# A change to a kernel

A Trainium2 kernel in Tile. Each change is traced through the code before it is run; then its result is given, and at the end why.

## The inputs

From the reference program:

~~~python
D_MODEL = 1024
BATCH = 1
SEQ = 512
DEPTH = 1
MEM_LEN = 256
POOL_WINDOWS = (2, 4, 8, 16)
POOL_GROUPS = 4
POOL_GROUP_DIM = D_MODEL // 8
POOL_DIM = POOL_GROUPS * POOL_GROUP_DIM
MLA_HEADS = 8
QK_NOPE_DIM = 128
QK_ROPE_DIM = 64
V_HEAD_DIM = 128
Q_LORA_RANK = 384
KV_LORA_RANK = 256
MLA_V_DIM = MLA_HEADS * V_HEAD_DIM
ROPE_THETA = 10000.0
Q_BLOCK = 128
XATTN_HEADS = 4
XATTN_HEAD_DIM = 128
XATTN_DIM = XATTN_HEADS * XATTN_HEAD_DIM
N_BRANCHES = 3
IN_SPLIT_SIZES = (POOL_DIM, Q_LORA_RANK, KV_LORA_RANK, QK_ROPE_DIM, XATTN_DIM, N_BRANCHES * D_MODEL)
D_IN = sum(IN_SPLIT_SIZES)
N_GROUPS = 4
EXPERTS_PER_GROUP = 8
N_EXPERTS = N_GROUPS * EXPERTS_PER_GROUP
TOP_K = 2
D_EXPERT = D_MODEL // 4
MOE_BLOCK = 128
RMS_EPS = 1e-6
NEG_INF = -1e30
kernel_name = "hybrid_pool_mla_memxattn_hmoe"
~~~

The reference program's inputs, by name, type and shape:

~~~text
x: float32 [1, 512, 1024]
mem: float32 [1, 256, 1024]
positions: int32 [1, 512]
mix_norm_g: float32 [1, 1024]
w_in: float32 [1, 1024, 4800]
gate_b: float32 [1, 3, 1024]
q_norm_g: float32 [1, 384]
w_uq: float32 [1, 384, 1536]
kv_norm_g: float32 [1, 256]
w_uk: float32 [1, 256, 1024]
w_uv: float32 [1, 256, 1024]
pool_w: float32 [1, 4, 128, 128]
pool_scale: float32 [1, 512]
mem_norm_g: float32 [1, 1024]
w_mem_kv: float32 [1, 1024, 1024]
w_br_pool: float32 [1, 512, 1024]
w_br_mla: float32 [1, 1024, 1024]
w_br_mem: float32 [1, 512, 1024]
w_out: float32 [1, 1024, 1024]
ffn_norm_g: float32 [1, 1024]
w_router_group: float32 [1, 1024, 4]
b_router_group: float32 [1, 4]
w_router_expert: float32 [1, 1024, 32]
b_router_expert: float32 [1, 32]
w_gate_e: float32 [1, 32, 1024, 256]
w_up_e: float32 [1, 32, 1024, 256]
w_down_e: float32 [1, 32, 256, 1024]
final_norm_g: float32 [1024]
~~~

## The kernel

This version passes the check below. Parts that the changes do not touch are left out, as marked.

~~~python
from contextlib import ExitStack
import numpy as np
import concourse.bass as bass
import concourse.tile as tile
from concourse import mybir
from concourse._compat import with_exitstack
F32 = mybir.dt.float32
F32R = mybir.dt.float32r
BF16 = mybir.dt.bfloat16
I32 = mybir.dt.int32
AF = mybir.ActivationFunctionType
OP = mybir.AluOpType
AX = mybir.AxisListType.X
PSUM = bass.MemoryType.PSUM
DRAM = bass.MemoryType.DRAM
T = 512
D = 1024
MEM = 256
KD = 8
HEADS = 8
XHEADS = 4
WINDOWS = (2, 4, 8, 16)
NG = 4
EPG = 8
NE = 32
DE = 256
CAP = 64
EPS = 1e-6
NEG = -1e30
C_IDENT, C_ONES, C_IOTA1, C_TOKS, C_IO4, C_IO32 = 0, 128, 256, 320, 448, 452
C_TOKID, C_TILE, C_INVF, C_SGN, C_CNT, C_END = 484, 488, 492, 493, 494, 558
B_IDENT, B_ONES, B_MASK, B_TRI = 0, 128, 256, 384
P_MIX, P_MEM, P_Q, P_KV, P_PS, P_GB, P_FFN, P_END = 0, 8, 16, 19, 21, 25, 49, 57
@with_exitstack
def trunk_and_moe(ctx, tc, a, out):
    nc = tc.nc
    v, s, g, pe = nc.vector, nc.scalar, nc.gpsimd, nc.tensor
    def pool(name, **kw):
        return tc.tile_pool(name=name, bufs=1, reuse_waits="tile", **kw)
    opened = []
    class Scope:
        def __init__(self, name, **kw):
            self.cm = pool(name, **kw)
            self.p = self.cm.__enter__()
            opened.append(self)
        def close(self):
            self.cm.__exit__(None, None, None)
            opened.remove(self)
    cst = Scope("cst").p
# ... lines 50 to 53 left out
    UA = UAs.p
    ACs = Scope("ac")
    AC = ACs.p
    UBs = Scope("ub")
    UB = UBs.p
# ... lines 59 to 62 left out
    PA = PAs.p
    n = [0]
    def nm(b):
        n[0] += 1
        return f"{b}{n[0]}"
    def at(dt=F32, shape=(128, 512)):
        return UA.tile(list(shape), dt, tag="u", name=nm("u"), bufs=8)
    def bt(dt=F32, shape=(128, 512)):
        return UB.tile(list(shape), dt, tag="u", name=nm("u"), bufs=5)
    def wt(tag, dt=F32R):
        return G2.tile([128, 1024], dt, tag=tag, name=nm(tag), bufs=3)
    def box():
        c = [W0.tile([128, 2, T], F32R, tag="e0", name=nm("box"), bufs=6) for _ in range(6)]
        return [x[:, i] for x in c for i in range(2)]
    def act(dt=F32):
        return AC.tile([128, 512], dt, tag="a", name=nm("a"), bufs=8)
    def gt(dt=F32, shape=(128, 512)):
        return G1.tile(list(shape), dt, tag="g", name=nm("g"), bufs=36)
    def mt(dt=F32, shape=(128, 512)):
        return G2.tile(list(shape), dt, tag="m", name=nm("m"), bufs=6)
    def rt(dt=F32, shape=(128, 1024)):
        return UA.tile(list(shape), dt, tag="r", name=nm("r"), bufs=3)
    def bank(p, tag, bufs, shape=(128, 512)):
        return p.tile(list(shape), F32, tag=tag, name=nm(tag), bufs=bufs)
    def mmb():
        return bank(PA, "mm", 4)
    K = cst.tile([128, C_END], F32, name="K")
    PR = cst.tile([128, P_END], F32, name="PR")
    KB = cst.tile([128, 512], BF16, name="KB")
    ident = K[:, C_IDENT:C_IDENT + 128]
    ones = K[:, C_ONES:C_ONES + 128]
    eps = cst.tile([128, 1], F32, name="eps")
    wr = cst.tile([128, KD, 36], F32, name="wr")
    brb = cst.tile([128, 36], F32, name="brb")
    sync = nc.sync
    def sub_lo(lo, x, hi, eng):
        eng.tensor_tensor(lo, x, hi.bitcast(F32), op=OP.subtract)
    def split(hi, lo, x, eng=None, scale=None):
        if scale is None:
            s.copy(hi, x)
            sub_lo(lo, x, hi, eng or v)
        else:
            s.activation(hi, x, AF.Copy, scale=scale)
            v.scalar_tensor_tensor(lo, x, scale, hi.bitcast(F32), op0=OP.mult, op1=OP.subtract)
    def rsqrt(dst, ms, inv):
        s.activation(dst, ms, AF.Sqrt, bias=eps[:, 0:1], scale=inv)
        v.reciprocal(dst, dst)
    GORDER = [(1, d) for d in range(KD)] + [(2, 0)] + [(0, d) for d in range(KD)] + [(2, d) for d in range(1, KD)]
# ... lines 111 to 126 left out
    LD = 3
    class Stream:
        raw, done, at = {}, {}, 0
        nload = nsplit = 0
        def load(self, upto):
            while self.nload < min(upto, len(chunks)):
                name, i, cols = chunks[self.nload]
                r = rt()
                sync.dma_start(r[:, :cols], a[name][i][:, :cols])
                self.raw[self.nload] = r
                self.nload += 1
        def split(self, upto):
            while self.nsplit < min(upto, len(chunks)):
                c = self.nsplit
                self.load(c + 1)
                cols = chunks[c][2]
                r = self.raw.pop(c)
                hi, lo = wt("wh"), wt("wl")
                name = chunks[c][0]
                on_v = name == "w_o" or c < 3
                s.copy(hi[:, :cols], r[:, :cols])
                sub_lo(lo[:, :cols], r[:, :cols], hi[:, :cols], v if on_v else g)
                self.done[c] = (hi, lo)
                self.nsplit += 1
        def use(self, name, i, ahead=2):
            c = self.at
            assert chunks[c][:2] == (name, i), (chunks[c], name, i)
            self.at += 1
            self.split(c + 1 + ahead)
            self.load(self.nsplit + LD)
            return self.done.pop(c)
    WS = Stream()
    def mm3(ps, terms, start=True, stop=True):
        m = len(terms)
        for i, (lh, ll, rh, rl) in enumerate(terms):
            pe.matmul(ps, lhsT=lh, rhs=rh, start=start and i == 0, stop=False)
            pe.matmul(ps, lhsT=lh, rhs=rl, start=False, stop=False)
        for i, (lh, ll, rh, rl) in enumerate(terms):
            pe.matmul(ps, lhsT=ll, rhs=rh, start=False, stop=stop and i == m - 1)
    def kterms(w, rhs, n=KD, base=0):
        return [(w[0][:, (base + k) * 128:(base + k + 1) * 128], w[1][:, (base + k) * 128:(base + k + 1) * 128], rhs[k][0], rhs[k][1])
                for k in range(n)]
    late = []
    def defer(n, f):
        late.append([n, f])
    def tick():
        for e in late:
            e[0] -= 1
        for e in [e for e in late if e[0] <= 0]:
            late.remove(e)
            e[1]()
    order = tc.manual_schedule()
# ... lines 179 to 184 left out
    def warm_up(n):
        for i in range(n):
            pe.matmul(wps, lhsT=wz[:, 0:128], rhs=wz, start=True, stop=True)
# ... lines 188 to 190 left out
    Q = [slice(256 * j, 256 * j + 256) for j in range(4)]
# ... lines 192 to 200 left out
    xs = [(xbox[2 * k], xbox[2 * k + 1]) if k < 6 else (bt(F32R), bt(F32R)) for k in range(KD)]
# ... lines 202 to 223 left out
    def unit(name, i, rhs):
        w = WS.use(name, i)
        ps = mmb()
        mm3(ps, kterms(w, rhs))
        tick()
        return ps
    def inproj(c):
        return unit("w_in", c, xs)
    def scaled(ps, alloc, eng=None):
        z = alloc()
        v.tensor_tensor(z, ps, rx, op=OP.mult)
        return z
    def squared(z):
        q = gt()
        s.activation(q, z, AF.Square)
        return q
    def latent_norm(sq):
        ps = mmb()
        for i, q in enumerate(sq):
            pe.matmul(ps, lhsT=ones, rhs=q, start=i == 0, stop=i == len(sq) - 1)
        r = gt()
        rsqrt(r, ps, 1.0 / (128 * len(sq)))
        return r
    def latent_end(z, r, gcol, res):
        v.scalar_tensor_tensor(z, z, PR[:, gcol:gcol + 1], r, op0=OP.mult, op1=OP.mult)
        h, l = gt(F32R), gt(F32R)
        split(h, l, z, g)
        res.append((h, l))
    ms = []
    macc = [None]
    def mem_prep(k2):
        mr = mrs[k2]
        h, l = at(F32R, (128, 2, MEM)), at(F32R, (128, 2, MEM))
        for j in range(2):
            split(h[:, j], l[:, j], mr[:, j], scale=PR[:, P_MEM + 2 * k2 + j:P_MEM + 2 * k2 + j + 1])
            ms.append((h[:, j], l[:, j]))
        sq = gt()
        s.activation(sq, mr.rearrange("p a b -> p (a b)"), AF.Square)
        if macc[0] is None:
            macc[0] = sq
        else:
            v.tensor_tensor(macc[0], macc[0], sq, op=OP.add)
# ... lines 266 to 283 left out
    ps = mmb()
    pe.matmul(ps, lhsT=ones, rhs=acc, start=True, stop=True)
# ... lines 286 to 318 left out
    rmp = cst.tile([128, 2], F32, name="rmp")
# ... lines 320 to 350 left out
            def mix():
                ps = mmb()
                sl = slice(gi * 128, (gi + 1) * 128)
                mm3(ps, [(pw[0][:, sl], pw[1][:, sl], h, l)])
                yh, yl = gt(F32R), gt(F32R)
                def keep():
                    split(yh, yl, ps, scale=PR[:, P_PS + gi:P_PS + gi + 1])
                    yp[gi] = (yh, yl)
                defer(1, keep)
# ... lines 360 to 364 left out
    def softmax(S, w):
        st4 = cst.tile([128, 4], F32, tag="st4", name=nm("st4"), bufs=6)
        v.reduce_max(st4[:, 0:1], S[:, :w], axis=AX, negate=True)
        P = mt()
        s.activation(P[:, :w], S[:, :w], AF.Exp, bias=st4[:, 0:1], accum_out=st4[:, 1:2])
        def finish():
            v.reciprocal(st4[:, 2:3], st4[:, 1:2])
            v.tensor_scalar(P[:, :w], P[:, :w], st4[:, 2:3], None, op0=OP.mult)
        return P, finish
    def ptile():
        return UB.tile([128, 1664], F32R, tag="pt", name=nm("pt"), bufs=2)
    gates = [[None] * KD for _ in range(3)]
    gext = []
    def gate_alloc(b, d):
        if b == 1:
            return act()
        if b == 0:
            return at()
        if d == 0:
            return bt()
        if d <= 5:
            return gt()
        if not gext:
            gext.append(ptile())
        return gext[0][:, (d - 6) * 512:(d - 5) * 512].bitcast(F32)
# ... lines 390 to 413 left out
    GU = gate_units()
    def fill():
        next(GU, None)
        tick()
# ... lines 418 to 422 left out
        ps = mmb()
# ... lines 424 to 442 left out
        split(h, l, vps[j], scale=rmp[:, j:j + 1])
# ... lines 444 to 449 left out
        split(h, l, z, scale=128.0 ** -0.5)
        xq.append((h, l))
    ym = []
    for h_ in range(XHEADS):
# ... lines 454 to 456 left out
        for i in range(4):
            S = bank(PA, "s", 2)
# ... lines 459 to 475 left out
        ps = mmb()
        hs = slice(h_ * 128, (h_ + 1) * 128)
# ... lines 478 to 483 left out
    TWO_PI = 2.0 * np.pi
# ... lines 485 to 487 left out
    MAGIC = 12582912.0
    PI_LO = 3.1415925
    def table(quarter):
        t, m = gt(), mt()
        v.tensor_scalar(m, ang, 1.0 / TWO_PI, 0.25 * quarter, op0=OP.mult, op1=OP.add)
        v.tensor_scalar(m, m, MAGIC, -MAGIC, op0=OP.add, op1=OP.add)
        v.scalar_tensor_tensor(t, m, -c1, ang, op0=OP.mult, op1=OP.add)
        v.scalar_tensor_tensor(t, m, -c2, t, op0=OP.mult, op1=OP.add)
        v.scalar_tensor_tensor(t, m, -c3, t, op0=OP.mult, op1=OP.add)
        v.tensor_scalar(t, t, float(np.pi / 2) * quarter, PI_LO, op0=OP.add, op1=OP.min)
        v.tensor_scalar(t, t, -PI_LO, None, op0=OP.max)
        return t
    def swap(src):
        b = mt()
        for q in range(4):
            o = (q ^ 1) * 32
            s.copy(b[q * 32:(q + 1) * 32], src[o:o + 32])
        return b
# ... lines 506 to 519 left out
    for _ in GU:
# ... lines 521 to 525 left out
    scale = 192.0 ** -0.5
    Q2, V, QK, PT, yb = {}, {}, {}, {}, [None] * HEADS
    def proj_r(p):
        w = WS.use("w_r_", p)
        ps = mmb()
        mm3(ps, kterms(w, cq, 3))
        x, b = mt(), swap(ps)
        v.tensor_tensor(x, ps, cos, op=OP.mult)
# ... lines 534 to 536 left out
        def rest():
            A, B = Q2[p]
            s.activation(A[0:64], x[0:64], AF.Copy, scale=scale)
            s.activation(B[64:128], x[64:128], AF.Copy, scale=scale)
            v.scalar_tensor_tensor(A[64:128], x[0:64], scale, A[0:64].bitcast(F32), op0=OP.mult, op1=OP.subtract)
            v.scalar_tensor_tensor(B[0:64], x[64:128], scale, B[64:128].bitcast(F32), op0=OP.mult, op1=OP.subtract)
# ... lines 543 to 559 left out
    NP = NE // 2
    W = {e: [None] * 12 for e in range(NE)}
    pieces = []
    for p in range(NP):
        first = [(2 * p + b, c) for c in (0, 2) for b in range(2)]
        before = [(2 * p - 2 + b, c) for c in (8, 10) for b in range(2)] if p else []
        pieces += before + first if p == NP - 1 else first + before
        pieces += [(2 * p + b, c) for c in (4, 6) for b in range(2)]
    pieces += [(NE - 2 + b, c) for c in (8, 10) for b in range(2)]
    RING = 40
    ring = {"loaded": 0, "used": 0}
    def place(i):
        j = i % RING
        if j < 24:
            p, q, b = (W0, "e0", 6) if j < 6 else (W1, "e1", 18)
            t = p.tile([128, 2, T], F32, tag=q, name=nm("e"), bufs=b)
        elif j < 33:
            t = (rt() if j in (24, 27, 28) else wt("wl" if j >= 30 else "wh", F32)).rearrange("p (a b) -> p a b", b=T)
        elif j < 36:
            return [mt(), mt()]
        else:
            if j == 36:
                ring["ac"] = W1.tile([128, 8, T], F32, tag="ac", name=nm("ac"), bufs=1)
            t = ring["ac"][:, 2 * (j - 36):2 * (j - 36) + 2]
        return [t]
    def load_piece(i):
        e, c = pieces[i]
        ts = place(i)
        n_ = 2 // len(ts)
        for t in ts:
            if len(ts) == 2:
                t = t.unsqueeze(1)
            sync.dma_start(t, a["w_e"][e, :, c * T:(c + n_) * T].rearrange("p (k f) -> p k f", f=T))
            W[e][c:c + n_] = [t[:, j] for j in range(n_)]
            c += n_
    def load(upto):
        while ring["loaded"] < min(upto, len(pieces)):
            i = ring["loaded"]
            if i % RING == RING - 4 and upto < min(i + 4, len(pieces)):
                return
            if not RING - 4 <= i < RING:
                load_piece(i)
            ring["loaded"] += 1
    def used(n_):
        ring["used"] += n_
        load(ring["used"] + RING)
    def proj_v(p, half, w):
        if half == 0:
            V[p] = []
        ps = mmb().rearrange("p (a b) -> p a b", a=2)
        for i in range(2):
            ts_ = slice((2 * half + i) * 128, (2 * half + i + 1) * 128)
            mm3(ps[:, i], [(ckv[k][0][:, ts_], ckv[k][1][:, ts_], w[0][:, k * 256:(k + 1) * 256], w[1][:, k * 256:(k + 1) * 256])
                           for k in range(2)])
        if p % 2:
            h, l = bt(F32R), bt(F32R)
        else:
            h, l = hbox[8 + 2 * half], hbox[9 + 2 * half]
        h, l = (e.rearrange("p (a b) -> p a b", a=2) for e in (h, l))
        split(h, l, ps)
        V[p] += [(h[:, 0], l[:, 0]), (h[:, 1], l[:, 1])]
    def proj_q(h_, part):
        if part == 0:
            QK[h_] = [WS.use("w_qk", h_, 1 if h_ % 2 else 2), mmb()]
        w, ps = QK[h_][:2]
        mm3(ps, kterms(w, cq, 3)[part:part + 1], start=part == 0, stop=part == 2)
        if part == 2:
            qh, ql = hbox[4 * (h_ % 2)], hbox[4 * (h_ % 2) + 1]
            split(qh, ql, ps, scale=scale)
            QK[h_] = [qh, ql, w]
    def proj_k(h_):
        w = QK[h_].pop()
        ps = mmb()
        mm3(ps, kterms(w, ckv, 2, 3))
        kh, kl_ = hbox[4 * (h_ % 2) + 2], hbox[4 * (h_ % 2) + 3]
        split(kh, kl_, ps)
        QK[h_] += [kh, kl_]
    def scores(h_, i):
        qh, ql, kh, kl_ = QK[h_]
        A = Q2[h_ // 2][h_ % 2]
        w = (i + 1) * 128
        qs = slice(i * 128, w)
        S = bank(PA, "s", 2)
# ... lines 643 to 646 left out
        P, fin = softmax(S, w)
        PT[h_, i] = P
        defer(1, fin)
    def trans(h_, i):
        P = PT.pop((h_, i))
        if i == 3:
            PT[h_] = (ptile(), ptile())
        ph, pl = PT[h_]
        tp = bank(PA, "tp", 2, (128, 4, 128))
        for j in range(i + 1):
            pe.transpose(tp[:, j], P[:, j * 128:(j + 1) * 128], ident)
        split(score_blocks(ph, i), score_blocks(pl, i), tp[:, :i + 1])
    def mix_v(h_):
        ph, pl = PT.pop(h_)
        vv = V[h_ // 2]
        ps = mmb()
        hs = slice((h_ % 2) * 128, (h_ % 2) * 128 + 128)
        for n_, (vi, p) in enumerate(((0, ph), (1, ph), (0, pl))):
            for j in range(4):
                pe.matmul(ps[:, j * 128:], lhsT=vv[j][vi][:, hs], rhs=p[:, 512 * j:512 * j + T - j * 128],
                          start=n_ == 0 and j == 0, stop=n_ == 2 and j == 3)
        h, l = gt(F32R), gt(F32R)
        split(h, l, ps)
        yb[h_] = (h, l)
# ... lines 671 to 679 left out
    bl = {}
    def lat(d, ks, stop=False):
        if d not in bl:
            bl[d] = (WS.use("w_bl", d, 0 if d < 3 else 2), mmb())
        w, ps = bl[d]
        tm = [(w[0][:, k * 128:(k + 1) * 128], w[1][:, k * 128:(k + 1) * 128], yb[k][0], yb[k][1]) for k in ks]
        mm3(ps, tm, start=ks[0] == 0, stop=stop)
    SEQ = "S3 Q0 Q1 S2 t0 Q2 K S1 T3 PV T2 V S0 T1".split()
# ... lines 688 to 736 left out
    def merge(d):
        ps = bl[d][1]
        t = mt()
        v.tensor_tensor(t, ps, gates[1][d], op=OP.mult)
        v.tensor_tensor(t, t, part[d], op=OP.add)
        gates[1][d] = part[d] = None
        h, l = act(F32R), at(F32R)
        split(h, l, t, v if d == KD - 1 else g)
        merged.append((h, l))
# ... lines 746 to 751 left out
        lat(d, list(range(KD)), stop=True)
        merge(d)
    G1s.close()
    W1 = Scope("w1", side="right").p
    xd = dram.tile([T, D], F32, name="xd")
    xo = dram.tile([T, D], F32, name="xo")
# ... lines 758 to 761 left out
        w, ps = bl[d]
# ... lines 763 to 773 left out
    def logits(d, xr):
        for t in range(4):
            pe.matmul(lgs[:, t, 0:36], lhsT=xr[:, t * 128:(t + 1) * 128], rhs=wr[:, d], start=d == 0, stop=d == KD - 1)
    def warm(n):
        ps = bank(PB, "mm", 2)
        for i in range(n):
            pe.matmul(ps, lhsT=KB[:, 0:128], rhs=KB, start=True, stop=True)
    def row_sums(sq):
        st = bank(PB, "mm", 2, (128, 4))
        for t in range(4):
            pe.matmul(st[:, t:t + 1], lhsT=sq[:, t * 128:(t + 1) * 128], rhs=ones[:, 0:1], start=True, stop=True)
        return st
    def turn_x(d, xr):
        tp = bank(PB, "tr", 2, (128, 4, 128))
        for t in range(4):
            pe.transpose(tp[:, t], xr[:, t * 128:(t + 1) * 128], ident)
        return tp
    def keep_x(d, tp):
        s.copy(ACC[:, :, d], tp)
    def put_x(x, k, eng):
        for t in range(4):
            eng.dma_start(x[t * 128:(t + 1) * 128, k * 128:(k + 4) * 128], ACC[:, t, k:k + 4].rearrange("p a b -> p (a b)"))
    bl.clear()
    def row_major():
        return W1.tile([128, 8, T], F32, tag="ac", name=nm("ACC"), bufs=1).rearrange("p (t a) b -> p t (a b)", t=4).rearrange("p t (a b) -> p t a b", b=128)
    ACC = row_major()
    PAs.close()
    PBs = Scope("pb", space=PSUM)
    PB = PBs.p
# ... lines 803 to 805 left out
    XB = W1.tile([128, 3, T], F32, name="XB")
    def load_x(d):
        if d < KD:
            xrs.append(XB[:, d % 3])
            sync.dma_start(xrs[d], a["xT"][:, d])
    load_x(0)
    for d in range(KD):
# ... lines 813 to 827 left out
        if d == KD - 2:
            msq = cst.tile([128, 4], F32, name="msq")
# ... lines 830 to 850 left out
    r2 = cst.tile([128, 4], F32, name="r2")
# ... lines 852 to 859 left out
    def ct2(dt=F32):
        return C2.tile([128, 1024], dt, tag="y", name=nm("y"), bufs=3)
    XG = [ct2(), XB[:, 0:2].rearrange("p a b -> p (a b)")]
# ... lines 863 to 865 left out
    L = R1[:, :, 0:36]
    v.tensor_tensor(L, lgs[:, :, 0:36], r2.unsqueeze(2).broadcast_to([128, 4, 36]), op=OP.mult)
    v.tensor_tensor(L, L, brb.unsqueeze(1).broadcast_to([128, 4, 36]), op=OP.add)
    sm = sm[:, 0:64].rearrange("p (a b) -> p a b", b=4)
    def bc(x, *shape):
        while len(x.shape) < len(shape):
            x = x.unsqueeze(len(x.shape))
        return x.broadcast_to(list(shape))
    def row(c, w):
        return K[:, c:c + w].unsqueeze(1).broadcast_to([128, 4, w])
    def first_max(dst, x, tmp, mx, ix, c, w, op=OP.is_equal):
        v.tensor_reduce(mx, x, axis=AX, op=OP.max)
        v.tensor_tensor(tmp, x, bc(mx, 128, 4, w), op=OP.is_equal)
        v.scalar_tensor_tensor(tmp, tmp, -100.0, row(c, w), op0=OP.mult, op1=OP.add)
        v.tensor_reduce(ix, tmp, axis=AX, op=OP.min)
        v.tensor_tensor(dst, tmp, bc(ix, 128, 4, w), op=op)
# ... lines 882 to 900 left out
    tokr = cst.tile([128, 4, 2], F32R, name="tokr")
    g.tensor_copy(tokr, bc(K[:, C_TOKID:C_TOKID + 4], 128, 4, 2))
    Ab = cst.tile([128, 4, NE], BF16, name="Ab")
    v.tensor_tensor(Ab, A1, A2, op=OP.add)
    cps = bank(PB, "mm", 2, (128, 4, 32))
    for t in range(4):
        for j in range(t):
            pe.matmul(cps[:, t], lhsT=KB[:, B_ONES:B_ONES + 128], rhs=Ab[:, j], start=j == 0, stop=False)
        pe.matmul(cps[:, t], lhsT=KB[:, B_TRI:B_TRI + 128], rhs=Ab[:, t], start=t == 0, stop=True)
    warm(5)
    code = cst.tile([128, 4, NE], F32, name="code")
    v.scalar_tensor_tensor(code, cps, 1.0, Ab, op0=OP.add, op1=OP.mult)
    PBs.close()
    PC = Scope("pc", space=PSUM).p
    iota = K[:, C_IOTA1:C_IOTA1 + CAP].unsqueeze(1).unsqueeze(1)
    toks = K[:, C_TOKS:C_TOKS + 128].unsqueeze(1).broadcast_to([128, 4, 128])
    HALF = (slice(0, CAP), slice(CAP, 2 * CAP))
    def ut(shape, dt=F32):
        return at(dt, shape)
    class Pair:
        def __init__(self, p, cd, inf, wts=None):
            self.cd, self.inf, self.wts, self.xe = cd, inf, wts, []
            self.XG = XG[p % 2]
        def onehot(self):
            self.P = ut((128, 4, 128), F32R) if self is PP[2] else C2.tile([128, 4, 128], F32R, tag="P", name=nm("P"), bufs=2)
            v.tensor_tensor(self.P.rearrange("p t (a b) -> p t a b", b=CAP), iota.broadcast_to([128, 4, 2, CAP]),
                            self.cd.unsqueeze(3).broadcast_to([128, 4, 2, CAP]), op=OP.is_equal)
        def by_slot(self, x, w):
            ips = bank(PC, "at", 1, (128, w))
            for t in range(4):
                pe.matmul(ips, lhsT=self.P[:, t], rhs=x[:, t], start=t == 0, stop=t == 3)
            return ips
        def place(self, tok):
            self.ix = cst.tile([128, 1], I32, tag="ix", name=nm("ix"), bufs=6)
            v.tensor_scalar(self.ix, tok, float(T), None, op0=OP.add)
            return self.ix
        def fetch(self, tok):
            ix = self.place(tok)
            g.indirect_dma_start(out=self.XG, out_offset=None, in_=xd[:, :], in_offset=bass.IndirectOffsetOnAxis(ap=ix[:, :1], axis=0),
                                 bounds_check=T - 1, oob_is_err=False)
        def pick_x(self, k):
            if k % 4 == 0:
                self.xps = bank(PC, "xe", 2, (128, 4, 128))
                self.xe.append(ut((128, 4, 128)))
            for t in range(4):
                pe.matmul(self.xps[:, k % 4], lhsT=ACC[:, t, k], rhs=self.P[:, t].bitcast(F32), start=t == 0, stop=t == 3)
            s.activation(self.xe[-1][:, k % 4], self.xps[:, k % 4], AF.Copy, scale=PR[:, P_FFN + k:P_FFN + k + 1])
        def turn_x(self, c):
            ps = bank(PC, "xe", 2, (128, 4, 128))
            for j in range(4):
                k = 4 * c + j
                pe.transpose(ps[:, j], self.XG[:, k * 128:(k + 1) * 128], ident)
            x = ut((128, 4, 128))
            for j in range(4):
                k = P_FFN + 4 * c + j
                s.activation(x[:, j], ps[:, j], AF.Copy, scale=PR[:, k:k + 1])
            self.xe.append(x)
        def info(self):
            ips = self.by_slot(self.inf, 8)
            it = cst.tile([128, 10], F32, tag="it", name=nm("it"), bufs=5)
            v.tensor_copy(it[:, 0:8], ips)
            v.tensor_tensor(it[:, 8:9], it[:, 4:5], it[:, 5:6], op=OP.add)
            for b, r in enumerate(HALF):
                v.tensor_tensor(it[r, 9:10], it[r, b:b + 1], it[r, b + 2:b + 3], op=OP.add)
            self.it, self.rs, self.wt = it, it[:, 8:9], it[:, 9:10]
        def up(self, k):
            if k == 0:
                self.gu = bank(PC, "gu", 2)
            gu = self.gu
            for b, r in enumerate(HALF):
                pe.matmul(gu[r], lhsT=self.xe[k // 4][:, k % 4, r], rhs=self.wts[b][k], start=k == 0, stop=k == KD - 1)
            if k == KD - 1:
                self.a = ut((128, 512))
                s.activation(self.a[:, 0:256], gu[:, 0:256], AF.Silu, scale=self.rs)
                v.scalar_tensor_tensor(self.a[:, 0:256], gu[:, 256:512], self.rs, self.a[:, 0:256], op0=OP.mult, op1=OP.mult)
        def turn(self):
            tp = bank(PC, "at", 1, (128, 2, 128))
            for j in range(2):
                pe.transpose(tp[:, j], self.a[:, j * 128:(j + 1) * 128], ident)
            self.aT = self.a[:, 256:512].rearrange("p (a b) -> p a b", a=2)
            s.copy(self.aT, tp)
        def down(self, xs=None):
            y = ct2()
            for hf in range(2):
                hs = slice(hf * 512, (hf + 1) * 512)
                ps = self.down_half(hf)
                if hf:
                    v.tensor_scalar(y[:, hs], ps, self.wt, None, op0=OP.mult)
                else:
                    s.activation(y[:, hs], ps, AF.Copy, scale=self.wt)
                if xs is not None:
                    v.scalar_tensor_tensor(xs[:, hs], ps, self.wt, xs[:, hs], op0=OP.mult, op1=OP.add)
            g.indirect_dma_start(out=xo[:, :], out_offset=bass.IndirectOffsetOnAxis(ap=self.ix[:, :1], axis=0), in_=y, in_offset=None,
                                 bounds_check=T - 1, oob_is_err=False, compute_op=OP.add)
        def down_half(self, hf):
            y = bank(PC, "y", 2)
            for k in range(2):
                for b, r in enumerate(HALF):
                    pe.matmul(y[r], lhsT=self.aT[:, k, r], rhs=self.wts[b][8 + 2 * k + hf], start=k == 0, stop=k == 1)
            return y
    def pairs(x):
        return x.rearrange("p t (b a) -> p t a b", b=2)
    PP = [Pair(p, pairs(code)[:, :, p], None) for p in range(NP)]
    for q in PP[:3]:
        q.onehot()
    v.tensor_reduce(sm[:, 6], t4, axis=AX, op=OP.add)
    v.scalar_tensor_tensor(sm[:, 9], sm[:, 8], 1.0, sm[:, 6], op0=OP.add, op1=OP.mult)
    v.reciprocal(sm[:, 10], sm[:, 9])
    v.tensor_tensor(sm[:, 11], sm[:, 10], sm[:, 8], op=OP.mult)
    Wd = R1[:, :, 96:128]
# ... lines 1011 to 1014 left out
    INF = cst.tile([128, 4, NE // 2, 8], F32R, name="INF")
    v.tensor_copy(INF[:, :, :, 0:2], pairs(Wd))
    v.tensor_tensor(INF[:, :, :, 2:4], pairs(Wd), INF[:, :, :, 0:2].bitcast(F32), op=OP.subtract)
    v.tensor_copy(INF[:, :, :, 4], bc(r2, 128, 4, 16))
    v.tensor_tensor(INF[:, :, :, 5], bc(r2, 128, 4, 16), INF[:, :, :, 4].bitcast(F32), op=OP.subtract)
    v.tensor_copy(INF[:, :, :, 6], bc(tok, 128, 4, 16))
    v.tensor_copy(INF[:, :, :, 7], bc(tok, 128, 4, 16))
    nt = cst.tile([128, NE // 2 + 2], F32, name="nt")
    flag = cst.tile([128, 1], I32, name="flag")
    def tiles():
        mps = bank(PC, "y", 2, (128, 32))
        for t in range(4):
            pe.matmul(mps, lhsT=KB[:, B_ONES:B_ONES + 128], rhs=Ab[:, t], start=t == 0, stop=t == 3)
        v.reduce_max(nt[:, 0:16], mps.rearrange("p (b a) -> p a b", b=2), axis=AX)
        v.reduce_max(nt[:, 16:17], nt[:, 0:16], axis=AX)
        v.tensor_scalar(flag, nt[:, 16:17], float(CAP), None, op0=OP.is_gt)
    for p in range(NP):
        PP[p].inf = INF[:, :, p]
    def overflow():
        cdd = dram.tile([NP, 128, 4, 2], F32, name="cdd")
        ind = dram.tile([NP, 128, 4, 8], F32, name="ind")
        ntd = dram.tile([128, NP], F32, name="ntd")
        cdp = ut((128, 4, NP, 2))
        v.tensor_copy(cdp, pairs(code))
        for t in range(4):
            sync.dma_start(cdd[:, :, t].rearrange("a p b -> p a b"), cdp[:, t])
            sync.dma_start(ind[:, :, t].rearrange("a p b -> p a b"), INF[:, t].bitcast(F32))
        sync.dma_start(ntd, nt[:, 0:16])
        with tc.For_i(0, NP, 1) as p:
            ct = cst.tile([128, 2], F32, name="ct")
            sync.dma_start(ct[:, 0:1], ntd[:, bass.ds(p, 1)])
            more = cst.tile([128, 1], I32, name="more")
            v.tensor_scalar(more, ct[:, 0:1], float(CAP), None, op0=OP.is_gt)
            with tc.If(nc.values_load(more[0:1, 0:1], min_val=0, max_val=1) > 0):
                cd = cst.tile([128, 4, 2], F32, name="cd")
                fr = ut((128, 4, 8))
                inf = cst.tile([128, 4, 8], F32R, name="inf")
                sync.dma_start(cd, cdd[bass.ds(p, 1)].rearrange("a p t b -> p (a t) b"))
                sync.dma_start(fr, ind[bass.ds(p, 1)].rearrange("a p t b -> p (a t) b"))
                v.tensor_copy(inf, fr)
                wts = []
                for b in range(2):
                    src = a["w_e"].rearrange("(q two) p f -> q two p f", two=2)[bass.ds(p, 1), b].rearrange("a p f -> p (a f)")
                    wts.append([])
                    for c in range(0, 12, 2):
                        t = W1.tile([128, 2, T], F32, tag="e1", name=nm("e"), bufs=18)
                        sync.dma_start(t, src[:, c * T:(c + 2) * T].rearrange("p (k f) -> p k f", f=T))
                        wts[b] += [t[:, j] for j in range(2)]
                left = cst.tile([128, 8], F32, name="left")
                v.tensor_scalar(left[:, 0:7], K[:, C_IOTA1:C_IOTA1 + 7], float(CAP), ct[:, 0:1], op0=OP.mult, op1=OP.is_lt)
                v.reduce_sum(left[:, 7:8], left[:, 0:7], axis=AX)
                last = cst.tile([128, 1], I32, name="last")
                v.tensor_scalar(last, left[:, 7:8], 1.0, None, op0=OP.add)
                with tc.For_i(1, nc.values_load(last[0:1, 0:1], min_val=2, max_val=8), 1):
                    v.tensor_scalar(cd, cd, -float(CAP), None, op0=OP.add)
                    q = Pair(1, cd, inf, wts)
                    q.onehot()
                    q.info()
                    q.fetch(q.it[:, 6:7])
                    q.turn_x(0)
                    q.turn_x(1)
                    for k in range(KD):
                        q.up(k)
                    q.turn()
                    q.down()
    SEQ0 = "X0 b1 X1 b2 X2 U0 X3 U1 X4 U2 X5 U3 X6 U4 X7 U5 j0 o U6 j1 x0 U7 L x1 j2 j f".split()
    SEQM = "o U0 U1 j U2 t U3 x0 D U4 n U5 x1 U6 f U7 R".split()
    SEQL = "t D U0 U1 N U2 U3 U4 U5 U6 U7".split()
    def rows_in(dst, ix=None):
        if ix is None:
            for t in range(4):
                g.dma_start(dst[:, t].rearrange("p a b -> p (a b)"), xo[t * 128:(t + 1) * 128])
        else:
            g.indirect_dma_start(out=dst, out_offset=None, in_=xo[:, :], in_offset=bass.IndirectOffsetOnAxis(ap=ix[:, :1], axis=0),
                                 bounds_check=T - 1, oob_is_err=False)
    def rows_out(src, ix):
        g.indirect_dma_start(out=out[0], out_offset=bass.IndirectOffsetOnAxis(ap=ix[:, :1], axis=0), in_=src, in_offset=None,
                             bounds_check=T - 1, oob_is_err=False)
    def norm(x, f):
        s.activation(junk, x, AF.Square, accum_out=f[:, 0:1])
        s.activation(f[:, 1:2], f[:, 0:1], AF.Sqrt, bias=eps[:, 0:1], scale=1.0 / D)
        v.reciprocal(f[:, 2:3], f[:, 1:2])
        v.scalar_tensor_tensor(x, x, f[:, 2:3], gf, op0=OP.mult, op1=OP.mult)
    def all_rows():
        for t in range(4):
            x = ACC[:, t].rearrange("p a b -> p (a b)")
            norm(x, fs[:, t])
            sync.dma_start(out[0, t * 128:(t + 1) * 128], x)
    def wide():
        return W0.tile([128, 2, T], F32, tag="e0", name=nm("e"), bufs=6).rearrange("p a b -> p (a b)")
    fs = cst.tile([128, 6, 4], F32, name="fs")
    for p, q in enumerate(PP):
        q.wts = [W[2 * p], W[2 * p + 1]]
        last = p == NP - 1
        for op in (SEQ0 if p == 0 else SEQL if last else SEQM):
            n_ = int(op[1]) if len(op) > 1 else p + 3
            if op[0] == "U":
                q.up(n_)
                if n_ % 2:
                    used(2)
            elif op[0] == "X":
                q.pick_x(n_)
            elif op[0] == "b":
                PP[n_].fetch(PP[n_].by_slot(tokr, 2)[:, 0:1])
            elif op[0] == "x" and not last:
                PP[p + 1].turn_x(n_)
            elif op == "L":
                PP[0].place(PP[0].it[:, 6:7])
                for i in range(RING - 4, RING):
                    load_piece(i)
            elif op == "n" and p == 1:
                tiles()
            elif op[0] in "ojf" and n_ < NP:
                if op[0] == "o":
                    PP[n_].onehot()
                if op[0] == "j":
                    PP[n_].info()
                if op[0] == "f":
                    PP[n_].fetch(PP[n_].it[:, 6:7])
            elif op == "t":
                PP[p - 1].turn()
            elif op == "D":
                PP[p - 1].down(xa if last else None)
                used(4)
                if last:
                    rows_in(xs, q.ix)
            elif op == "R" and p == NP - 2:
                gf, xa, xs, o, junk = (wide() for _ in range(5))
                g.memset(xa, 0.0)
                g.memset(xs, 0.0)
                g.dma_start(gf, a["final_g"].broadcast_to([128, D]))
                ACC = row_major()
                rows_in(ACC)
                rows_in(xa, q.ix)
            elif op == "N":
                all_rows()
                norm(xa, fs[:, 4])
                rows_out(xa, PP[p - 1].ix)
    q.turn()
    f = fs[:, 5]
    s.activation(f[:, 0:1], eps, AF.Sqrt)
    order.__exit__(None, None, None)
    with tc.If(nc.values_load(flag[0:1, 0:1], min_val=0, max_val=1) > 0):
        overflow()
        rows_in(ACC)
        all_rows()
        rows_in(xs, q.ix)
    order = tc.manual_schedule()
    order.__enter__()
    hs = [slice(hf * 512, hf * 512 + 512) for hf in range(2)]
    for hf in range(2):
        ps = q.down_half(hf)
        v.scalar_tensor_tensor(xs[:, hs[hf]], ps, q.wt, xs[:, hs[hf]], op0=OP.mult, op1=OP.add)
        s.activation(junk[:, hs[hf]], xs[:, hs[hf]], AF.Square, accum_out=f[:, hf:hf + 1])
        if hf == 0:
            v.tensor_scalar(f[:, 2:3], f[:, 0:1], 1.0 / D, EPS, op0=OP.mult, op1=OP.add)
    v.tensor_tensor(o[:, hs[0]], xs[:, hs[0]], gf[:, hs[0]], op=OP.mult)
    s.activation(f[:, 3:4], f[:, 1:2], AF.Sqrt, bias=f[:, 2:3], scale=1.0 / D)
    v.reciprocal(f[:, 3:4], f[:, 3:4])
    s.activation(o[:, hs[0]], o[:, hs[0]], AF.Copy, scale=f[:, 3:4])
    v.scalar_tensor_tensor(o[:, hs[1]], xs[:, hs[1]], f[:, 3:4], gf[:, hs[1]], op0=OP.mult, op1=OP.mult)
    rows_out(o, q.ix)
    order.__exit__(None, None, None)
    while opened:
        opened[-1].close()
def score_blocks(t, i):
    b = t[:, 128 * i:128 * i + 128]
    return bass.AP(tensor=b.tensor, offset=b.offset, ap=[list(b.ap[0]), [384, i + 1], [1, 128]])
def layout(i):
    f = lambda x: np.ascontiguousarray(x)
    c = np.zeros((128, C_END), np.float32)
    ar = np.arange(128)
    c[:, C_IDENT:C_IDENT + 128] = np.eye(128)
    c[:, C_ONES:C_ONES + 128] = 1.0
    b = np.concatenate([np.eye(128), np.ones((128, 128)), np.where(ar[None, :] > ar[:, None], NEG, 0.0),
                        ar[:, None] < ar[None, :]], axis=1).astype(np.float32)
    c[:, C_IOTA1:C_IOTA1 + CAP] = np.arange(1, CAP + 1)
    c[:, C_TOKS:C_TOKS + 128] = np.arange(128)
# ... lines 1193 to 1198 left out
    c[:, C_INVF] = np.tile(invf, 4)
    c[:, C_SGN] = np.tile(np.repeat(np.array([-1.0, 1.0]), 32), 2)
    for gi, w in enumerate(WINDOWS):
        c[:, C_CNT + 16 * gi:C_CNT + 16 * (gi + 1)] = np.float32(w) / np.minimum(np.arange(16) + 1, w).astype(np.float32)
    def cols(x, m):
        return x.reshape(m, 128).T
    p = np.concatenate([cols(i["mix_norm_g"], 8), cols(i["mem_norm_g"], 8), cols(i["q_norm_g"], 3), cols(i["kv_norm_g"], 2),
                        cols(i["pool_scale"], 4), cols(i["gate_b"], 24), cols(i["ffn_norm_g"], 8)], axis=1)
    def ktile(w):
        return w.reshape(-1, 128, w.shape[1]).transpose(1, 0, 2)
    def mtiles(w, m):
        k = w.shape[0] // 128
        return f(w.reshape(k, 128, m, 128).transpose(2, 1, 0, 3).reshape(m, 128, k * 128))
    w = i["w_in"][0]
    rope = w[:, 1152:1216]
    order = np.concatenate([w[:, 896:1152], w[:, 512:896], rope, rope, w[:, 0:512], w[:, 1216:]], axis=1)
# ... lines 1215 to 1219 left out
    gu = np.concatenate([i["w_gate_e"][0].reshape(NE, KD, 128, DE), i["w_up_e"][0].reshape(NE, KD, 128, DE)], axis=3)
    gu = gu.transpose(0, 2, 1, 3).reshape(NE, 128, 4096)
# ... lines 1222 to 1244 left out
def kernel(**inputs):
    import concourse.bacc as bacc
    from concourse.bass_utils import run_bass_kernel_spmd
    arrays = layout({k: np.asarray(x) for k, x in inputs.items()})
    nc = bacc.Bacc("TRN2", target_bir_lowering=False, num_devices=1)
    aps = {k: nc.dram_tensor(f"in_{k}", x.shape, mybir.dt.from_np(x.dtype), kind="ExternalInput").ap() for k, x in arrays.items()}
    out = nc.dram_tensor("out_0_dram", (1, T, D), F32, kind="ExternalOutput").ap()
    with tile.TileContext(nc) as tc:
        trunk_and_moe(tc, aps, out)
    r = run_bass_kernel_spmd(nc, [{f"in_{k}": x for k, x in arrays.items()}], core_ids=[0])
    return r.results[0]["out_0_dram"]
~~~

## The check

Each version is built for the chip and then run in the instruction-level simulator with its race detector on. The run must end, and the outputs must be finite and agree with the reference within bounds. A version can fail by a data race, a semaphore race, a deadlock, NaN or inf, wrong values, a read of memory that it has not written, or a refusal by the build. The simulator fills memory that was never written with NaN and refuses most reads of bytes that still belong to an earlier tile. Tile gives a tile its slot at its first write; tiles of one tag take their slots in the order in which the code first writes them, while other ready work may be reordered; a deadlock over slots is found when the kernel is built.

## Change 1, to the kernel above

~~~diff
--- before.py
+++ after.py
@@ -569,7 +569,7 @@
     RING = 40
     ring = {"loaded": 0, "used": 0}
     def place(i):
-        j = i % RING
+        j = i % RING if i < 2 * RING else (i - 2 * RING) % (RING - 4)
         if j < 24:
             p, q, b = (W0, "e0", 6) if j < 6 else (W1, "e1", 18)
             t = p.tile([128, 2, T], F32, tag=q, name=nm("e"), bufs=b)
@@ -595,14 +595,14 @@
     def load(upto):
         while ring["loaded"] < min(upto, len(pieces)):
             i = ring["loaded"]
-            if i % RING == RING - 4 and upto < min(i + 4, len(pieces)):
+            if i == 2 * RING - 4 and upto < i + 4:
                 return
             if not RING - 4 <= i < RING:
                 load_piece(i)
             ring["loaded"] += 1
     def used(n_):
         ring["used"] += n_
-        load(ring["used"] + RING)
+        load(max(min(ring["used"] + RING, 3 * RING - 4), ring["used"] + RING - 4))
     def proj_v(p, half, w):
         if half == 0:
             V[p] = []
@@ -915,11 +915,12 @@
     iota = K[:, C_IOTA1:C_IOTA1 + CAP].unsqueeze(1).unsqueeze(1)
     toks = K[:, C_TOKS:C_TOKS + 128].unsqueeze(1).broadcast_to([128, 4, 128])
     HALF = (slice(0, CAP), slice(CAP, 2 * CAP))
+    extra = [False]
     def ut(shape, dt=F32):
-        return at(dt, shape)
+        return W1.tile(list(shape), dt, tag="e1", name=nm("u"), bufs=18) if extra[0] else at(dt, shape)
     class Pair:
-        def __init__(self, p, cd, inf, wts=None):
-            self.cd, self.inf, self.wts, self.xe = cd, inf, wts, []
+        def __init__(self, p, cd, inf, wts=None, scattered=False):
+            self.cd, self.inf, self.wts, self.xe, self.scattered = cd, inf, wts, [], scattered
             self.XG = XG[p % 2]
         def onehot(self):
             self.P = ut((128, 4, 128), F32R) if self is PP[2] else C2.tile([128, 4, 128], F32R, tag="P", name=nm("P"), bufs=2)
@@ -963,6 +964,12 @@
             for b, r in enumerate(HALF):
                 v.tensor_tensor(it[r, 9:10], it[r, b:b + 1], it[r, b + 2:b + 3], op=OP.add)
             self.it, self.rs, self.wt = it, it[:, 8:9], it[:, 9:10]
+            self.rw = self.rs
+        def where(self):
+            tk = cst.tile([128, 4], F32, tag="tk", name=nm("tk"), bufs=1)
+            v.tensor_scalar(tk, K[:, C_TILE:C_TILE + 4], self.it[:, 6:7], -1.0, op0=OP.subtract, op1=OP.mult)
+            self.PT = ut((128, 4, 128), F32R)
+            v.tensor_tensor(self.PT, toks, tk.unsqueeze(2).broadcast_to([128, 4, 128]), op=OP.is_equal)
         def up(self, k):
             if k == 0:
                 self.gu = bank(PC, "gu", 2)
@@ -972,35 +979,47 @@
             if k == KD - 1:
                 self.a = ut((128, 512))
                 s.activation(self.a[:, 0:256], gu[:, 0:256], AF.Silu, scale=self.rs)
-                v.scalar_tensor_tensor(self.a[:, 0:256], gu[:, 256:512], self.rs, self.a[:, 0:256], op0=OP.mult, op1=OP.mult)
+                v.scalar_tensor_tensor(self.a[:, 0:256], gu[:, 256:512], self.rw, self.a[:, 0:256], op0=OP.mult, op1=OP.mult)
         def turn(self):
             tp = bank(PC, "at", 1, (128, 2, 128))
             for j in range(2):
                 pe.transpose(tp[:, j], self.a[:, j * 128:(j + 1) * 128], ident)
             self.aT = self.a[:, 256:512].rearrange("p (a b) -> p a b", a=2)
             s.copy(self.aT, tp)
-        def down(self, xs=None):
-            y = ct2()
+        def down(self):
+            y = self.y = [ct2()] if self.scattered else [ct2(F32R), ct2(F32R)]
             for hf in range(2):
                 hs = slice(hf * 512, (hf + 1) * 512)
                 ps = self.down_half(hf)
-                if hf:
-                    v.tensor_scalar(y[:, hs], ps, self.wt, None, op0=OP.mult)
+                if not self.scattered:
+                    s.activation(y[0][:, hs], ps, AF.Copy, scale=self.wt)
+                    v.scalar_tensor_tensor(y[1][:, hs], ps, self.wt, y[0][:, hs].bitcast(F32), op0=OP.mult, op1=OP.subtract)
+                elif hf:
+                    v.tensor_scalar(y[0][:, hs], ps, self.wt, None, op0=OP.mult)
                 else:
-                    s.activation(y[:, hs], ps, AF.Copy, scale=self.wt)
-                if xs is not None:
-                    v.scalar_tensor_tensor(xs[:, hs], ps, self.wt, xs[:, hs], op0=OP.mult, op1=OP.add)
-            g.indirect_dma_start(out=xo[:, :], out_offset=bass.IndirectOffsetOnAxis(ap=self.ix[:, :1], axis=0), in_=y, in_offset=None,
-                                 bounds_check=T - 1, oob_is_err=False, compute_op=OP.add)
-        def down_half(self, hf):
-            y = bank(PC, "y", 2)
+                    s.activation(y[0][:, hs], ps, AF.Copy, scale=self.wt)
+            if self.scattered:
+                g.indirect_dma_start(out=xo[:, :], out_offset=bass.IndirectOffsetOnAxis(ap=self.ix[:, :1], axis=0), in_=y[0], in_offset=None,
+                                     bounds_check=T - 1, oob_is_err=False, compute_op=OP.add)
+        def down_half(self, hf, y=None):
+            more = y is not None
+            if not more:
+                y = bank(PC, "y", 2)
             for k in range(2):
                 for b, r in enumerate(HALF):
-                    pe.matmul(y[r], lhsT=self.aT[:, k, r], rhs=self.wts[b][8 + 2 * k + hf], start=k == 0, stop=k == 1)
+                    pe.matmul(y[r], lhsT=self.aT[:, k, r], rhs=self.wts[b][8 + 2 * k + hf], start=k == 0 and not more, stop=k == 1)
             return y
+    def combine(i, q):
+        t, hs = i // 2, slice((i % 2) * 512, (i % 2) * 512 + 512)
+        cb = bank(PC, "cb", 1) if i % 2 else bank(PC, "xe", 2)
+        for j in range(2):
+            pe.matmul(cb, lhsT=q.PT[:, t], rhs=q.y[j][:, hs], start=j == 0, stop=j == 1)
+        dst = ACC[:, t].rearrange("p a b -> p (a b)")[:, hs]
+        v.tensor_tensor(dst, dst, cb, op=OP.add)
     def pairs(x):
         return x.rearrange("p t (b a) -> p t a b", b=2)
-    PP = [Pair(p, pairs(code)[:, :, p], None) for p in range(NP)]
+    SC = 9
+    PP = [Pair(p, pairs(code)[:, :, p], None, scattered=p < SC) for p in range(NP)]
     for q in PP[:3]:
         q.onehot()
     v.tensor_reduce(sm[:, 6], t4, axis=AX, op=OP.add)
@@ -1071,53 +1090,56 @@
                     q.onehot()
                     q.info()
                     q.fetch(q.it[:, 6:7])
+                    q.where()
                     q.turn_x(0)
                     q.turn_x(1)
                     for k in range(KD):
                         q.up(k)
                     q.turn()
                     q.down()
+                    for i in range(8):
+                        combine(i, q)
     SEQ0 = "X0 b1 X1 b2 X2 U0 X3 U1 X4 U2 X5 U3 X6 U4 X7 U5 j0 o U6 j1 x0 U7 L x1 j2 j f".split()
-    SEQM = "o U0 U1 j U2 t U3 x0 D U4 n U5 x1 U6 f U7 R".split()
-    SEQL = "t D U0 U1 N U2 U3 U4 U5 U6 U7".split()
-    def rows_in(dst, ix=None):
-        if ix is None:
-            for t in range(4):
-                g.dma_start(dst[:, t].rearrange("p a b -> p (a b)"), xo[t * 128:(t + 1) * 128])
-        else:
-            g.indirect_dma_start(out=dst, out_offset=None, in_=xo[:, :], in_offset=bass.IndirectOffsetOnAxis(ap=ix[:, :1], axis=0),
-                                 bounds_check=T - 1, oob_is_err=False)
-    def rows_out(src, ix):
-        g.indirect_dma_start(out=out[0], out_offset=bass.IndirectOffsetOnAxis(ap=ix[:, :1], axis=0), in_=src, in_offset=None,
-                             bounds_check=T - 1, oob_is_err=False)
-    def norm(x, f):
-        s.activation(junk, x, AF.Square, accum_out=f[:, 0:1])
-        s.activation(f[:, 1:2], f[:, 0:1], AF.Sqrt, bias=eps[:, 0:1], scale=1.0 / D)
-        v.reciprocal(f[:, 2:3], f[:, 1:2])
-        v.scalar_tensor_tensor(x, x, f[:, 2:3], gf, op0=OP.mult, op1=OP.mult)
-    def all_rows():
-        for t in range(4):
-            x = ACC[:, t].rearrange("p a b -> p (a b)")
-            norm(x, fs[:, t])
-            sync.dma_start(out[0, t * 128:(t + 1) * 128], x)
+    SEQM = "o U0 c U1 j c U2 c t c U3 x0 D n U4 w c U5 c x1 c U6 f c U7".split()
+    SEQL = "t D U0 U1 U2 U3 U4 U5 U6 U7".split()
+    todo = []
+    fs = cst.tile([128, 5, 4], F32, name="fs")
     def wide():
         return W0.tile([128, 2, T], F32, tag="e0", name=nm("e"), bufs=6).rearrange("p a b -> p (a b)")
-    fs = cst.tile([128, 6, 4], F32, name="fs")
     for p, q in enumerate(PP):
         q.wts = [W[2 * p], W[2 * p + 1]]
         last = p == NP - 1
+        if p == NP - 2:
+            gf = XG[0]
+            g.dma_start(gf, a["final_g"].broadcast_to([128, D]))
+        if last:
+            while todo:
+                todo.pop(0)()
+            order.__exit__(None, None, None)
+            with tc.If(nc.values_load(flag[0:1, 0:1], min_val=0, max_val=1) > 0):
+                extra[0] = True
+                overflow()
+                extra[0] = False
+            order = tc.manual_schedule()
+            order.__enter__()
+            q.rw = fs[:, 0, 3:4]
+            v.tensor_tensor(q.rw, q.rs, q.wt, op=OP.mult)
         for op in (SEQ0 if p == 0 else SEQL if last else SEQM):
             n_ = int(op[1]) if len(op) > 1 else p + 3
             if op[0] == "U":
                 q.up(n_)
                 if n_ % 2:
                     used(2)
+            elif op == "c" and todo:
+                todo.pop(0)()
             elif op[0] == "X":
                 q.pick_x(n_)
             elif op[0] == "b":
                 PP[n_].fetch(PP[n_].by_slot(tokr, 2)[:, 0:1])
             elif op[0] == "x" and not last:
                 PP[p + 1].turn_x(n_)
+            elif op == "w" and SC <= p < NP - 1:
+                q.where()
             elif op == "L":
                 PP[0].place(PP[0].it[:, 6:7])
                 for i in range(RING - 4, RING):
@@ -1134,46 +1156,48 @@
             elif op == "t":
                 PP[p - 1].turn()
             elif op == "D":
-                PP[p - 1].down(xa if last else None)
+                PP[p - 1].down()
                 used(4)
-                if last:
-                    rows_in(xs, q.ix)
-            elif op == "R" and p == NP - 2:
-                gf, xa, xs, o, junk = (wide() for _ in range(5))
-                g.memset(xa, 0.0)
-                g.memset(xs, 0.0)
-                g.dma_start(gf, a["final_g"].broadcast_to([128, D]))
-                ACC = row_major()
-                rows_in(ACC)
-                rows_in(xa, q.ix)
-            elif op == "N":
-                all_rows()
-                norm(xa, fs[:, 4])
-                rows_out(xa, PP[p - 1].ix)
-    q.turn()
-    f = fs[:, 5]
-    s.activation(f[:, 0:1], eps, AF.Sqrt)
-    order.__exit__(None, None, None)
-    with tc.If(nc.values_load(flag[0:1, 0:1], min_val=0, max_val=1) > 0):
-        overflow()
-        rows_in(ACC)
-        all_rows()
-        rows_in(xs, q.ix)
-    order = tc.manual_schedule()
-    order.__enter__()
+                if p == SC:
+                    ACC = row_major()
+                    for t in range(4):
+                        g.dma_start(ACC[:, t].rearrange("p a b -> p (a b)"), xo[t * 128:(t + 1) * 128])
+                if p > SC:
+                    todo += [lambda i=i, q=PP[p - 1]: combine(i, q) for i in range(8)]
+    junk, o = wide(), wide()
     hs = [slice(hf * 512, hf * 512 + 512) for hf in range(2)]
+    s.activation(fs[:, 4, 0:1], q.a[:, 0:1], AF.Sqrt, scale=0.0)
+    ys = [bank(PC, "y", 2) for hf in range(2)]
+    for t in range(4):
+        x = ACC[:, t].rearrange("p a b -> p (a b)")
+        todo.pop(0)()
+        todo.pop(0)()
+        if t == 1:
+            q.turn()
+        for hf in range(2):
+            pe.matmul(ys[hf], lhsT=q.P[:, t].bitcast(F32), rhs=x[:, hs[hf]], start=t == 0, stop=False)
+        f = fs[:, t]
+        s.activation(junk, x, AF.Square, accum_out=f[:, 0:1])
+        s.activation(f[:, 1:2], f[:, 0:1], AF.Sqrt, bias=eps[:, 0:1], scale=1.0 / D)
     for hf in range(2):
-        ps = q.down_half(hf)
-        v.scalar_tensor_tensor(xs[:, hs[hf]], ps, q.wt, xs[:, hs[hf]], op0=OP.mult, op1=OP.add)
-        s.activation(junk[:, hs[hf]], xs[:, hs[hf]], AF.Square, accum_out=f[:, hf:hf + 1])
+        q.down_half(hf, ys[hf])
+    for t in range(4):
+        x = ACC[:, t].rearrange("p a b -> p (a b)")
+        v.reciprocal(fs[:, t, 2:3], fs[:, t, 1:2])
+        v.scalar_tensor_tensor(x, x, fs[:, t, 2:3], gf, op0=OP.mult, op1=OP.mult)
+        sync.dma_start(out[0, t * 128:(t + 1) * 128], x)
+    f = fs[:, 4]
+    for hf in range(2):
+        s.activation(junk[:, hs[hf]], ys[hf], AF.Square, accum_out=f[:, hf:hf + 1])
+        v.tensor_tensor(o[:, hs[hf]], ys[hf], gf[:, hs[hf]], op=OP.mult)
         if hf == 0:
             v.tensor_scalar(f[:, 2:3], f[:, 0:1], 1.0 / D, EPS, op0=OP.mult, op1=OP.add)
-    v.tensor_tensor(o[:, hs[0]], xs[:, hs[0]], gf[:, hs[0]], op=OP.mult)
     s.activation(f[:, 3:4], f[:, 1:2], AF.Sqrt, bias=f[:, 2:3], scale=1.0 / D)
     v.reciprocal(f[:, 3:4], f[:, 3:4])
     s.activation(o[:, hs[0]], o[:, hs[0]], AF.Copy, scale=f[:, 3:4])
-    v.scalar_tensor_tensor(o[:, hs[1]], xs[:, hs[1]], f[:, 3:4], gf[:, hs[1]], op0=OP.mult, op1=OP.mult)
-    rows_out(o, q.ix)
+    v.tensor_scalar(o[:, hs[1]], o[:, hs[1]], f[:, 3:4], None, op0=OP.mult)
+    g.indirect_dma_start(out=out[0], out_offset=bass.IndirectOffsetOnAxis(ap=q.ix[:, :1], axis=0), in_=o, in_offset=None,
+                         bounds_check=T - 1, oob_is_err=False)
     order.__exit__(None, None, None)
     while opened:
         opened[-1].close()
~~~

### Trace

1. The hunks, in order.
- `place`: period 36 from piece 80, so no later piece uses tag `ac`.
- `load`, `used`: guard only at 76, look-ahead 40 then 36.
- `ut`: tag `e1` during `overflow`. `Pair` gains `scattered`, `rw` and `where` (`tk`, `PT` in tag `u`).
- `up` reads `rw`. `down` takes one or two `y` tiles. `down_half` can continue a group.
- `combine`: banks `cb` (new) and `xe`, adds into `ACC`. `SC = 9`.
- Overflow loop: `where` and eight combines.
- New sequences, `gf = XG[0]`, and the `If` moved before pair 15.
- `ACC` reloaded from `xo` at p = 9; new tail on banks `ys`.

2. Do the PSUM banks fit? `PC` holds `at` 1, `xe` 2, `gu` 2, `y` 2 and `cb` 1, which is 8 of 8. `PAs.close()` and `PBs.close()` come earlier. `combine` asks `xe` for (128, 512) fp32, 2 KiB, the size of (128, 4, 128). The pool fits with no bank spare.

3. Does the ring load into a slot still needed? There are 192 pieces.
- used = 36 to 39 gives upto < 80, and the guard holds piece 76 until pieces 36 to 39 in `ac` are consumed.
- used = 76 gives upto 116. Piece 115 has j = 35, whose earlier tenant 75 is consumed.
- used = 82 gives max(116, 118). Piece 116 has j = 0, and tenant 80 is consumed.
- From there piece i follows tenant i − 36, and i < used + 36 means that tenant is counted.
- `SEQM` counts 2, 2, 4 (`D`), 2, 2, matching `first + before`. `SEQL` starts with `D`, matching `before + first`.

4. Is `ac` free at p = 9? Pair 0 uses 8 pieces and each later pair 12, but the list offsets must be counted. Pair p ≥ 1 starts at 8 + 12(p − 1), so pair 6 covers 68 to 79. Pieces 76 to 79 are its c = 4, 6 weights, last read by `U7` at p = 6. `row_major()` comes three pairs later, after `PP[8].down()`, the last scatter into `xo`. Tile derives the read-after-write on the tile `xo`. The first write that fills `xo` lies in lines left out.

5. Are `e1` slots free in the `If`? At the start of p = 15, used = 8 + 14·12 = 176. Pieces 176 to 191 have j = 96 % 36 = 24 up to 35, then 0 to 3. None falls in 6 to 23, so all 18 are free. Overflow needs `cdp`, `fr`, 12 weights, `PT`, two `xe` tiles and `a`: 18 at most. In `e0`, pieces 188 to 191 hold four slots and `junk` and `o` take the other two of six.

6. Tag `y` in `C2`, `bufs=3`. `XG[0]` holds one slot to the end, leaving two. `SEQM` has four `c` after `D` and four before the next `D`. The eight combines of `PP[9]`, queued at p = 10, finish before `D` of p = 11 writes the next two tiles. At p = 15 `while todo` drains the last four of `PP[13]`, so overflow finds both free. `D` then queues eight for `PP[14]`, and the tail pops 2 × 4 = 8. No pop meets an empty list.

7. Tag `u`, `bufs=8`. `PT[p]` lives from `w` at p to the fourth `c` of p + 2. At the start of p the live tiles are two `xe`, `a[p−1]`, `PT[p−1]` and `PT[p−2]`, five in all. `x0` follows `U3` and the fourth `c`, which free two. The peak stays at six or below. `where` runs for p = 9 to 14, exactly the pairs that are combined. It reads `it`, written three pairs earlier and live until `D` of p + 1.

8. Does `gf` overwrite gathered rows? `PP[14]` uses `XG[0]`, fetched at p = 11 and read by `x0`, `x1` at p = 13. At p = 13, `f` has n_ = 16 and is skipped. The DMA at p = 14 is therefore the last writer. Overflow's `Pair(1, …)` uses `XG[1]`, which `PP[15]` finished reading at p = 14.

9. Is `q.P` of pair 15 alive in the tail? It is written at p = 12, and no `o` runs after that outside the `If`. Overflow's `onehot` takes the second of the two `P` slots. `it` and `ix` each need at most three slots there.

10. The index in `where`. `tk = (C_TILE − it6)·(−1) = it6 − C_TILE`. `place` adds T, so `it6` is token − 512. `PT` is right when column t of `C_TILE` is 128t − 512; an empty slot then gives 512 − 128t ≥ 128 and matches nothing. The lines that fill `C_TILE` and define `tok` are left out. No printed line contradicts the formula.

11. The tail group. `ys[hf]` starts at t = 0 over all 128 partitions and 512 columns. The Trainium skill, "PSUM — Partial Sum Buffer", states that a starting matmul clears the bits of its own bank only and that each write sets them again. `q.turn()` writes bank `at` and the combines write `xe` and `cb`. `down_half` with `more` has `start=False`, so each 64-partition half adds onto the gathered rows. Both operands are fp32 in SBUF, and N = 512 fills one bank.

12. Values in the tail.
- The expert weight enters through `rw = rs·wt`, and the down projection is linear in it.
- `rw` sits in `fs[:, 0, 3:4]`; trip t = 0 writes only columns 0 to 2. It is written before `U7` reads it.
- `Sqrt` with `scale=0.0` reads `q.a` after `U7` and yields 0.
- Empty slots have a zero `P` column and `rs` = 0, so they give sqrt(EPS), which is finite, and index 512 is dropped by `bounds_check=T - 1`.
- `pairs` joins codes a and a + 16. With 8 experts per group these lie in different groups, so top-2 inside a group repeats no index; the routing lines are partly left out.

13. Operand legality and neighbours. `combine`'s add and the `stt` into `y[1]` each take one PSUM input. `y[0]`, `y[1]` and `PT` are written as F32R before the F32R matmul. ScalarE `Square` and the VectorE multiply both read `ys[hf]`. The same skill page counts read against read on one bank as a collision, and Tile serialises any two engines on one bank of a tile. The in-place scaling of `x` follows the `ys` matmuls in code, a write-after-read on `ACC` that Tile orders.

14. Removed waits. The memsets go together with their tiles `xa` and `xs`; `rows_in` and `all_rows` go too, but `ACC` stays, with its loads and its row norms written inline. The final scatter overwrites rows that `sync.dma_start(out[0, …], x)` wrote. The two queues give no order by themselves. The order comes from Tile's write-after-write tracking on `out`, with the scatter traced last and naming all of `out[0]`.

15. Weighing. No printed line shows a fault. Banks, `e0` and `e1` are full but sufficient. The riskiest new access is overflow's use of `e1` while pair 15's weights are resident, closed by `(i - 2 * RING) % (RING - 4)`, which puts those pieces outside `e1`. The open risks, in order, are the unseen `C_TILE`, which would give wrong values, and a build refusal around the moved `If`. The version should pass.

Verdict before the run: it passes the check (chance of passing: 66 in 100).

### Result

The version passed the check. It also gave the right result on a Trainium2 chip.

## Why change 1 passed

A near version deadlocked:

~~~text
DeadlockException: Deadlock detected!
Tile u1341_6429 (needed by I-6425, BassTileConditionalBlock from kernel.py::1118) is waiting for a slot of tag 'u' of pool 'ua' (bufs=8); only 4 of that tag's slots are held (by u1323_6332, u1329_6357, u1333_6374, u1336_6391), but this control-flow block can't start until as many are free as its body uses.
If the tiles on a line above must be live at the same time, raise bufs= for their tag or give some of them another tag.
  line 1273, in kernel: with tile.TileContext(nc) as tc:
~~~

From that version to this one:

~~~diff
--- before.py
+++ after.py
@@ -916,6 +916,7 @@
     toks = K[:, C_TOKS:C_TOKS + 128].unsqueeze(1).broadcast_to([128, 4, 128])
     HALF = (slice(0, CAP), slice(CAP, 2 * CAP))
+    extra = [False]
     def ut(shape, dt=F32):
-        return at(dt, shape)
+        return W1.tile(list(shape), dt, tag="e1", name=nm("u"), bufs=18) if extra[0] else at(dt, shape)
     class Pair:
         def __init__(self, p, cd, inf, wts=None, scattered=False):
@@ -1117,5 +1118,7 @@
             order.__exit__(None, None, None)
             with tc.If(nc.values_load(flag[0:1, 0:1], min_val=0, max_val=1) > 0):
+                extra[0] = True
                 overflow()
+                extra[0] = False
             order = tc.manual_schedule()
             order.__enter__()
~~~

The tightest place is the `tc.If` around `overflow()`, now entered before pair 15 while its tiles are live. The rule comes from the near version's message: a control-flow block cannot start until as many slots of a tag are free as its body uses.

In the near version `ut` always returned `at(dt, shape)`, tag `u`, `bufs=8`. Four slots were held, likely the two `xe` tiles of `PP[15]`, `a` of `PP[14]` and `PT` of `PP[14]`, all last read after the block. Four were free. The body takes six through `ut`: `cdp`, `fr`, `PT`, two `xe` and `a`. The build found the deadlock.

`extra[0] = True` and `W1.tile(list(shape), dt, tag="e1", name=nm("u"), bufs=18) if extra[0]` move those six to `e1`. With the 12 weight tiles the body uses 18 of 18. All are free because `(i - 2 * RING) % (RING - 4)` gives the unconsumed pieces 176 to 191 j = 24 to 35 and 0 to 3, outside 6 to 23.

The kernel before the change also used tag `u` in `overflow`. Its `If` came after `q.turn()`, where only the last `a` was still needed and the body took five. Whether the overflow body executed in either run is not shown.

The trace in hindsight. Step 5 decided it: 18 `e1` tiles needed, 18 free. It did not count what the `If` would have needed in tag `u`.

Step 8 holds on recount: `f` has a one-letter name, so n_ = p + 3, and at p = 11 it fetches `PP[14]`.

Steps 4, 10 and 12 rested on left-out lines (first write of `xo`, `C_TILE` and `tok`, routing). The right values settle `C_TILE`, since pairs 9 to 14 go through `where`. The build accepting the moved `If` settles the second doubt. Values inside the overflow body remain open: no run shown confirms it.

To carry over. When a `tc.If` is moved to a point where tiles stay live across it, count, for each pool tag in which a tile that the body does not use stays live, the slots held at entry plus all tiles that the body allocates, and compare the sum with `bufs`.
